# A change to a kernel

A Trainium2 kernel in raw Bass for eight cores. Each change is traced through the code before it is run; then its result is given, and at the end why.

## The inputs

From the reference program:

~~~python
D_MODEL = 2048
BATCH = 8
SEQ = 2048
DEPTH = 1
CHUNK = 64
Q_BLOCK = 128
EPS = 1e-6
MIX_WIDTH = D_MODEL
DA_HEADS = 8
DA_V_DIM = (MIX_WIDTH // 2) // DA_HEADS
DA_QK_DIM = DA_V_DIM // 2
DA_WIDTH = DA_HEADS * DA_V_DIM
DA_QK_WIDTH = DA_HEADS * 2 * DA_QK_DIM
ML_HEADS = 4
ML_HEAD_DIM = (MIX_WIDTH // 2) // ML_HEADS
ML_WIDTH = ML_HEADS * ML_HEAD_DIM
CONV_K = 4
D_FF = 4 * D_MODEL
PLE_DIM = 256
SPLIT_SIZES = (DA_QK_WIDTH, DA_QK_WIDTH, DA_WIDTH,
               ML_WIDTH, ML_WIDTH, ML_WIDTH, ML_WIDTH, ML_HEADS, ML_HEADS,
               D_MODEL, D_MODEL)
IN_COLS = sum(SPLIT_SIZES)
NEG_INF = -1e30
kernel_name = 'hybrid_diffattn_mlstm_block'
def setup_inputs(seed: int = 0) -> dict:
    key = jax.random.key(seed)
    ks = jax.random.split(key, 24)
    f32 = jnp.float32
    def nrm(k, shape, scale):
        return jax.random.normal(k, shape, f32) * scale
    def gain(k, shape):
        return 1.0 + 0.05 * jax.random.normal(k, shape, f32)
    return {
        'x': nrm(ks[0], (BATCH, SEQ, D_MODEL), 1.0),
        'p': nrm(ks[1], (DEPTH, BATCH, SEQ, PLE_DIM), 1.0),
        'g_mix': gain(ks[2], (DEPTH, D_MODEL)),
        'w_in': nrm(ks[3], (DEPTH, D_MODEL, IN_COLS), D_MODEL ** -0.5),
        'conv_w': nrm(ks[4], (DEPTH, CONV_K, 2 * ML_WIDTH), CONV_K ** -0.5),
        'conv_b': nrm(ks[5], (DEPTH, 2 * ML_WIDTH), 0.02),
        'b_i': nrm(ks[6], (DEPTH, ML_HEADS), 0.1) - 1.0,
        'b_f': nrm(ks[7], (DEPTH, ML_HEADS), 0.5) + 3.0,
        'lam_q1': nrm(ks[8], (DEPTH, DA_QK_DIM), 0.1),
        'lam_k1': nrm(ks[9], (DEPTH, DA_QK_DIM), 0.1),
        'lam_q2': nrm(ks[10], (DEPTH, DA_QK_DIM), 0.1),
        'lam_k2': nrm(ks[11], (DEPTH, DA_QK_DIM), 0.1),
        'da_sub_g': gain(ks[12], (DEPTH, DA_V_DIM)),
        'ml_norm_g': gain(ks[13], (DEPTH, ML_WIDTH)),
        'w_pa': nrm(ks[14], (DEPTH, DA_WIDTH, D_MODEL), DA_WIDTH ** -0.5),
        'w_pb': nrm(ks[15], (DEPTH, ML_WIDTH, D_MODEL), ML_WIDTH ** -0.5),
        'w_o': nrm(ks[16], (DEPTH, D_MODEL, D_MODEL), D_MODEL ** -0.5),
        'g_mlp': gain(ks[17], (DEPTH, D_MODEL)),
        'w_up': nrm(ks[18], (DEPTH, D_MODEL, D_FF), D_MODEL ** -0.5),
        'w_down': nrm(ks[19], (DEPTH, D_FF, D_MODEL), D_FF ** -0.5),
        'g_ple': gain(ks[20], (DEPTH, D_MODEL)),
        'w_ple_gate': nrm(ks[21], (DEPTH, D_MODEL, D_MODEL), D_MODEL ** -0.5),
        'w_ple_proj': nrm(ks[22], (DEPTH, PLE_DIM, D_MODEL), PLE_DIM ** -0.5),
        'g_final': gain(ks[23], (D_MODEL,)),
    }
~~~

## The kernel

This version passes the check below. Parts that the changes do not touch are left out, as marked.

~~~python
import math
from contextlib import ExitStack
import numpy as np
import concourse.bass as bass
import concourse.mybir as mybir
from concourse.bass_utils import run_bass_kernel_spmd
F32 = mybir.dt.float32
BF16 = mybir.dt.bfloat16
AF = mybir.ActivationFunctionType
ALU = mybir.AluOpType
AX = mybir.AxisListType
S = 2048
# ... lines 13 to 15 left out
LAMBDA_INIT = 0.8 - 0.6 * math.exp(0.0)
C_AQ, C_AK, C_AV, C_MQ, C_MK, C_MV, C_MO, C_MI, C_MF, C_GA, C_GB = (
# ... lines 18 to 23 stand in the diff
        self.handle = handle
        self.step = step
# ... lines 26 to 28 left out
    def next(self, key):
        self.n += self.step
        assert key not in self.seen, key
        self.seen[key] = self.n
        return self.handle, self.step
    def at(self, key):
        return self.handle, (self.step if self.values is None else self.values[key])
# ... lines 36 to 39 left out
        self.engine = engine
        self.past = {}
    def wait_ge(self, handle, value):
        if self.past.get(handle.name, 0) < value:
            self.past[handle.name] = value
            self.engine.wait_ge(handle, value)
class Counts:
# ... lines 47 to 51 left out
    def __call__(self, name, step=1):
        if name not in self.all:
            handle = self.es.enter_context(self.nc.semaphore(name))
            known = None if self.values is None else self.values.get(name, {})
            self.all[name] = Count(handle, step, known)
        return self.all[name]
    def dma(self, name):
        return self("d_" + name, 16)
    def table(self):
# ... lines 61 to 79 stand in the diff
    rows = []
    def add(key, name, idx):
# ... lines 82 to 88 stand in the diff
            add(("wo", half, b), "w_o", b)
    def mlp(half, c, what):
        for b in range(8):
            add((what, half, c, b), "w_" + what, 8 * c + b)
# ... lines 93 to 109 left out
def fill_groups(h):
    out = []
    if 0 < h < 7:
        out += [(("qk", h + 1, t, n), 3.5) for t in range(4) for n in range(2)]
# ... lines 114 to 129 stand in the diff
    quarters = [(g, q, c / 4) for g, c in groups for q in range(4)]
    out = {name: [] for name, _ in places}
    spent, at = 0.0, 0
    for name, upto in places:
        while at < len(quarters) and spent < total * upto - 1e-9:
            g, q, c = quarters[at]
            out[name].append((g, q))
            spent += c
            at += 1
    for g, q, _ in quarters[at:]:
        out[places[-1][0]].append((g, q))
    return out
def attention_steps():
    steps = []
    for s in range(NU + 3):
        h, i = divmod(s, 16)
        parts = []
# ... lines 147 to 159 left out
        parts.sort(key=lambda p: p[1])
# ... lines 161 to 163 left out
    fill = {}
    for h in range(8):
        places = []
        base = 0.0
        for i in range(16):
            s = 16 * h + i
            parts = steps[s]
# ... lines 171 to 176 left out
def mlstm_steps():
    fill = {}
    for h in range(3):
        places = []
        for c in range(16):
            u = 16 * h + c
# ... lines 183 to 188 stand in the diff
        self.nc = nc
        self.es = es
        self.C = Counts(nc, es, values)
        self.map()
        self.steps = attention_steps()
        self.ml_fill = mlstm_steps()
        self.rows = blocks_table()
        self.slot = {key: s for key, _, _, s, _ in self.rows}
        self.drows = dense_rows()
# ... lines 198 to 201 left out
    def map(self):
        nc = self.nc
        def din(name, shape):
            return nc.dram_tensor(name, list(shape), F32, kind="ExternalInput").ap()
# ... lines 206 to 215 left out
        self.in_lam = din("lam", (1, 256))
        self.in_subg = din("sub_g", (1, 128))
# ... lines 218 to 223 stand in the diff
        Y0 = H0 + 32768
        H1 = Y0 + 32768
        AT = H1 + 32768
        Y1 = AT
        M = Y1 + 32768
        STG = M + 32768
        WO = STG + 16384
        SM = WO + 32768
        T = self.tile
# ... lines 233 to 279 left out
        self.gT = T("gT", STG + 14336, [8, 512], F32)
        self.xs = [T(f"xs{i}", AT + 32768 * i, [128, KC, 512], F32) for i in range(2)]
        self.lamt = T("lamt", Y0, [128, 4, 64], F32)
        self.qT = [T(f"qT{b}", Y0 + 8192 * b, [128, S], BF16) for b in range(2)]
        self.kT = [T(f"kT{b}", Y0 + 8192 * b + 4096, [128, S], BF16) for b in range(2)]
# ... lines 285 to 291 stand in the diff
        self.oa = [T(f"oa{i}", AT + 45056 + 4096 * i, [128, 8, 128], F32) for i in range(2)]
        self.yT = T("yT", AT + 53248, [128, 8, 128], BF16)
        self.ys = [T(f"ys{i}", AT + 55296 + 2048 * i, [128, 1024], BF16) for i in range(2)]
        C0 = AT + 59392
        self.junk = T("junk", AT + 81408, [128, 128], BF16)
# ... lines 297 to 301 left out
        self.gaa = T("gaa", GW + 768, [128, 64], F32)
        self.gA2 = T("gA2", GW + 1024, [64, 2], F32)
# ... lines 304 to 309 stand in the diff
        self.mq = [T(f"mq{b}", Y0 + 8192 * b, [128, 2, S], BF16) for b in range(2)]
        self.mk = [T(f"mk{b}", Y0 + 16384 + 8192 * b, [128, 2, S], BF16) for b in range(2)]
        mo = [AT]
# ... lines 313 to 331 left out
        self.ya = [T("ya0", Y0, [128, 8, 1024], BF16), T("ya1", Y1, [128, 8, 1024], BF16)]
# ... lines 333 to 339 stand in the diff
        self.xo = [T(f"xo{i}", Y1 + 2048 * i, [128, 512], F32) for i in range(4)]
        self.sqacc = T("sqacc", WO + 24576, [128, 2, 512], F32)
        self.rstd = T("rstd", WO + 24576 + 4096, [128, 2, 512], F32)
        self.rt = [T(f"rt{i}", STG + 2048 * i, [128, 512], F32) for i in range(3)]
        self.sq2 = [T("sq20", STG + 6144, [128, 512], F32), T("sq21", STG + 14336, [128, 512], F32)]
# ... lines 345 to 347 left out
        self.pb = [self.es.enter_context(nc.psum_tensor(f"pb{i}", [128, 512], F32))[:, :] for i in range(8)]
# ... lines 349 to 359 left out
    def dview(self, key, a=16, b=256):
# ... lines 361 to 363 left out
        if a.values is not None and key in a.values:
            return a.at(key)
        return v.at(key) if v.values is None or key in v.values else a.at(key)
    def tables(self):
        self.gbank = {}
        ring, k = (0, 1, 2, 3, 6, 7), 0
        self.p0 = []
        for t in range(4):
            gs = [("qk", 0, t, 0), ("qk", 0, t, 1)] + [("v", 0, 4 * t + j) for j in range(4)]
# ... lines 373 to 378 left out
        for h in range(8):
            for g, _ in fill_groups(h):
                self.gbank[g] = 6 + k % 2
                k += 1
        for h in range(1, 4):
# ... lines 384 to 396 stand in the diff
                row = rest.pop(0)
                self.dslot[row[0]] = self.dslot[ev[1]]
                self.after[ev[1]] = row
        self.xlist = [g for g in groups if g[0] == "wo"] + [("h2b", kc, tt) for kc in range(KC) for tt in range(2)]
# ... lines 401 to 406 stand in the diff
        if key[0] == "wo":
            return self.C("dve_dtook").at(key)
        return self.C("dve_norm").at(("m1", key[1], 0) if key[2] == 0 else ("m1", key[1]))
    def dense_events(self):
        out = []
        side = []
        def run(n=1):
            for _ in range(n):
                if side:
                    ev = side.pop(0)
                    if ev:
                        out.append(ev)
# ... lines 419 to 422 left out
        def merge(half):
# ... lines 424 to 435 stand in the diff
                        run()
                out.append(("free", ("pab", half, ng)))
# ... lines 438 to 444 left out
        def up(half, c):
# ... lines 446 to 448 left out
        def pg(half):
# ... lines 450 to 489 left out
    def pe(self, e):
        C, pb, pbb = self.C, self.pb, self.pbb
        w = Waiter(e)
        group, score, wt, pv = C("pe_group"), C("pe_score"), C("pe_wt"), C("pe_pv")
# ... lines 494 to 498 left out
        def quarter(g, q, first=False):
            b = self.gbank[g]
            if q == 0:
                bank(b)
                blk = block_of(g)
                w.wait_ge(*C.dma(f"w{self.slot[blk]}").at(blk))
            wv = self.wview(block_of(g))
            for kc in range(4 * q, 4 * q + 4):
                if first:
                    t = g[2]
                    w.wait_ge(*(C("pool_h") if kc % 4 == 3 else C("dve_h")).at((t, kc)))
# ... lines 510 to 516 stand in the diff
                busy[b] = self.evac(g)
        def gate_tokens(t):
# ... lines 519 to 578 left out
        for s, parts in enumerate(self.steps):
# ... lines 580 to 689 left out
        for ev in self.events:
            if ev[0] == "stat":
                _, job, tt = ev
# ... lines 693 to 700 left out
            ts = slice(512 * tt, 512 * tt + 512)
            ns = slice(128 * (m % 2), 128 * (m % 2) + 128)
            b = self.dindex[g] % 6
            o = bank(b)
# ... lines 705 to 711 stand in the diff
                for kc in range(8):
                    w.wait_ge(*C.dma(f"ry0_{kc}" if half == 0 else "ry1_0").at(0))
                    i = e.matmul(o, lhsT=wv[:, kc, ns], rhs=self.ya[half][:, kc, ts], start=kc == 0, stop=kc == 7)
            if kind == "yb":
# ... lines 716 to 718 left out
            if kind == "wo":
                for kc in range(KC):
                    w.wait_ge(*C("dve_merged").at((half, kc, tt)))
# ... lines 722 to 740 left out
    def dblock(self, g):
        kind, half, m = g[0], g[1], g[-2]
        if kind in ("ya", "yb"):
            return ("pab", half, m // 2)
        if kind == "pp":
            return ("pp", half)
        if kind in ("up", "down"):
# ... lines 748 to 754 stand in the diff
        return self.C("pool_sum").at(last)
    def act(self, e):
        C, pb, pbb = self.C, self.pb, self.pbb
        w = Waiter(e)
        took = C("act_took_group")
        def square_x(t, j):
            w.wait_ge(*(C.dma(f"x{(t % 2) * 4 + j // 2}").at(t) if t else C.dma(f"xf{j}").at(0)))
            dst = self.nacc if j == 0 else self.nsq[j % 2]
# ... lines 763 to 768 left out
            e.activation(out=dst, in_=self.xs[t % 2][:, 2 * j:2 * j + 2, :], func=AF.Square).then_inc(*C("act_xsq").next((t, j)))
        def norm_x(t):
            for kc in range(3, 16, 4):
# ... lines 772 to 775 left out
                e.activation(out=x, in_=x, func=AF.Copy, scale=self.gmix[:, kc:kc + 1]).then_inc(*C("act_xs").next((t, kc)))
# ... lines 777 to 782 left out
            e.activation(out=self.nrs, in_=pb[5], func=AF.Ln, bias=self.cst[:, 0:1], scale=1.0 / D).then_inc(*C("act_ln").next(t))
            w.wait_ge(*C("act_ln").at(t))
            e.activation(out=self.nrs, in_=self.nrs, func=AF.Exp, scale=-0.5).then_inc(*C("act_nrs").next(t))
        def take(g):
            w.wait_ge(*C("pe_group").at(g))
            b = self.gbank[g]
            if g[0] == "qk":
                _, h, t, n = g
# ... lines 791 to 794 left out
                dst = (self.qT if n == 0 else self.kT)[h % 2]
                e.activation(out=dst[:, 512 * t:512 * t + 512], in_=pb[b], func=AF.Copy).then_inc(*took.next(g))
            if g[0] == "v":
                _, p, tb = g
                if p == 1 and tb >= 14:
                    w.wait_ge(*C("dve_gates").at("gaa"))
# ... lines 801 to 806 stand in the diff
            w.wait_ge(*C("dve_taps").at((h, kind, n, t)))
            j = 8 * kind + 4 * n + t
# ... lines 809 to 811 left out
            e.activation(out=self.thb, in_=self.acc[j % 2], func=AF.Tanh, scale=16.0 if kind == 0 else 1.0).then_inc(*C("act_thb").next((h, kind, n, t)))
        def conv_taken(g):
            _, h, kind, n, t = g
            j = 8 * kind + 4 * n + t
            if j:
# ... lines 817 to 822 stand in the diff
            if j >= 2:
                w.wait_ge(*C("dve_conv").at((h, (j - 2) // 8, (j - 2) // 4 % 2, (j - 2) % 4)))
            elif h:
                w.wait_ge(*C("dve_conv").at((h - 1, 1, 1, 3)))
            e.activation(out=acc, in_=raw[:, 3:515], func=AF.Identity, bias=self.convb[:, kcg:kcg + 1], scale=self.convw[:, kcg, 3:4]).then_inc(*C("act_acc").next((h, kind, n, t)))
# ... lines 828 to 855 left out
        def gate_step(k):
            gate = C("act_gates")
            if k == 0:
                w.wait_ge(*C("dve_gates").at("absf"))
                w.wait_ge(*C("pool_const").at("one"))
                e.activation(out=self.gab, in_=self.gab, func=AF.Exp, scale=-1.0).then_inc(*gate.next("gexpf"))
# ... lines 862 to 885 left out
        for s, parts in enumerate(self.steps):
# ... lines 887 to 890 left out
            for part, quarters in parts:
                if part[0] == "E":
# ... lines 893 to 902 left out
                    dst = self.e1[s % 3] if m == 0 else self.e2[s % 2]
# ... lines 904 to 944 left out
        def part_b(u):
# ... lines 946 to 956 left out
            e.activation(out=self.mjunk, in_=psN[:, 0:256], func=AF.Square, scale=self.dmr[u % 2][:, 1:2], accum_out=self.ssm[:, u:u + 1]).then_inc(*C("act_hsq").next(u))
        def part_c(u):
# ... lines 959 to 961 left out
            e.activation(out=self.hmb[u % 2], in_=pb[2 + u % 2][:, 0:256], func=AF.Copy, scale=self.dmr[u % 2][:, 4:5]).then_inc(*C("act_hm").next(u))
        def part_d(u):
            h, c = divmod(u, 16)
            w.wait_ge(*C("pe_yb").at(u))
            if u >= 8:
                w.wait_ge(*C.dma(f"yb{(u // 4) % 2}").at(u // 4 - 2))
            for n in range(2):
                e.activation(out=self.ybs[(u // 4) % 2][:, n, 128 * (c % 4):128 * (c % 4) + 128], in_=pbb[2 + u % 2][:, 128 * n:128 * n + 128],
                             func=AF.Copy, scale=self.mlgc[:, 2 * h + n:2 * h + n + 1]).then_inc(*C("act_yb").next((u, n)))
# ... lines 971 to 986 left out
        dtook, sqr = C("act_dtook"), C("act_dsq")
        ups = pgs = wos = 0
        for ev in self.events:
            if ev[0] == "stat":
                _, job, tt = ev
# ... lines 992 to 995 left out
                e.activation(out=self.rstd[:, tt, :], in_=pb[6 + tt], func=AF.Ln, bias=self.cst[:, 0:1], scale=1.0 / D).then_inc(*C("act_dln").next((job, tt)))
                w.wait_ge(*C("act_dln").at((job, tt)))
                e.activation(out=self.rstd[:, tt, :], in_=self.rstd[:, tt, :], func=AF.Exp, scale=-0.5).then_inc(*C("act_rstd").next((job, tt)))
            if ev[0] != "group":
                continue
            g = ev[1:]
# ... lines 1002 to 1015 stand in the diff
                    w.wait_ge(*C("dve_u").at(self.ulist[ups - 3]))
                else:
                    w.wait_ge(*C("pool_sum").at(("wo", 1, 15, 1)))
                if g == ("up", 1, 1, 0, 0):
                    w.wait_ge(*C("pe_dense").at(("pp", 0, 15, 1)))
                    w.wait_ge(*C("dve_res").at(("pp", 0, 15, 1)))
                e.activation(out=self.rt[ups % 3], in_=o, func=AF.Relu).then_inc(*dtook.next(g))
                ups += 1
            if kind == "pg":
                w.wait_ge(*C("pe_dense").at(g))
# ... lines 1026 to 1029 left out
                e.activation(out=self.tg[pgs % 2], in_=o, func=AF.Tanh, scale=0.5).then_inc(*dtook.next(g))
                pgs += 1
            if kind in ("wo", "pp") or (kind == "down" and g[2] == 3):
                k = self.sqindex[g]
                if kind == "wo":
                    src = self.R[:, m, ts] if half == 0 else self.xo[k % 4]
                    buf, back = self.sq[k % 4], 4
                    w.wait_ge(*C("dve_dtook").at(g))
                if kind == "down":
                    src, buf, back = self.R[:, m, ts], self.sq2[k % 2], 2
                    w.wait_ge(*C("dve_dtook").at(g))
# ... lines 1041 to 1048 left out
                elif m > 2 or (m == 2 and back < 4 and self.sqlist[k - back][-2]):
                    w.wait_ge(*C("pool_sum").at(self.sqlist[k - back]))
# ... lines 1051 to 1053 left out
    def dve(self, e):
        C, pb, pbb = self.C, self.pb, self.pbb
        w = Waiter(e)
        took = C("dve_took_group")
        def add_x(t, j):
# ... lines 1059 to 1061 left out
            e.tensor_tensor(out=self.nacc, in0=self.nacc, in1=self.nsq[j % 2], op=ALU.add).then_inc(*C("dve_nacc").next((t, j)))
# ... lines 1063 to 1071 left out
        def take(g):
            w.wait_ge(*C("pe_group").at(g))
            _, h, t, n = g
# ... lines 1075 to 1079 left out
        def conv_last(h, kind, n, t):
            j = 8 * kind + 4 * n + t
            w.wait_ge(*C("act_thb").at((h, kind, n, t)))
            dst = (self.mq if kind == 0 else self.mk)[h % 2]
            e.scalar_tensor_tensor(out=dst[:, n, 512 * t:512 * t + 512], in0=self.thb, scalar=1.0, in1=self.acc[j % 2], op0=ALU.add,
                                   op1=ALU.mult).then_inc(*C("dve_conv").next((h, kind, n, t)))
        def conv(g):
            _, h, kind, n, t = g
# ... lines 1088 to 1206 left out
        for s, parts in enumerate(self.steps):
# ... lines 1208 to 1247 left out
        def part_b(u):
            h, c = divmod(u, 16)
            idx = 4 * c + h
            if c < 15:
                for n in range(2):
# ... lines 1253 to 1257 left out
                    else:
                        w.wait_ge(*C("dve_state").at((u - 1, n)))
                        e.scalar_tensor_tensor(out=self.cst_[:, n, :], in0=self.cst_[:, n, :], scalar=self.Gd[:, idx:idx + 1], in1=pb[4 + n][:, 0:257],
                                               op0=ALU.mult, op1=ALU.add).then_inc(*C("dve_state").next((u, n)))
# ... lines 1262 to 1271 left out
        def part_c(u):
            w.wait_ge(*C("act_hm").at(u))
            if u >= 2:
                w.wait_ge(*C("pe_yb").at(u - 2))
            e.scalar_tensor_tensor(out=self.ybt[u % 2], in0=self.tho[u % 3], scalar=1.0, in1=self.hmb[u % 2], op0=ALU.add, op1=ALU.mult).then_inc(*C("dve_yb").next(u))
# ... lines 1277 to 1290 stand in the diff
        dtook = C("dve_dtook")
        ups = pgs = 0
        xn = 0
        for ev in self.events:
            if ev[0] == "apply":
                _, job, kc = ev
                w.wait_ge(*C("act_rstd").at((job, 1)))
                dst = self.merged if job[1] == "1" else self.hT[1]
                gn = self.gmlp if job[0] == "m" else self.gple
                if kc == 0 and job != "m0":
                    w.wait_ge(*C("pe_dense").at({"m1": ("wo", 1, 15, 1), "p0": ("down", 0, 3, 15, 1), "p1": ("up", 1, 3, 15, 1)}[job]))
# ... lines 1302 to 1314 left out
            if ev[0] == "final":
                _, half, kc = ev
# ... lines 1317 to 1322 left out
            if ev[0] != "group":
                continue
            g = ev[1:]
            kind, half, m, tt = g[0], g[1], g[-2], g[-1]
# ... lines 1327 to 1341 stand in the diff
                w.wait_ge(*C.dma(f"xs{k % 3}").at(k))
                if half == 0:
                    dst = self.R[:, m, ts]
                else:
                    q = self.sqindex[g]
                    dst = self.xo[q % 4]
# ... lines 1348 to 1350 left out
                e.scalar_tensor_tensor(out=dst, in0=o, scalar=0.5, in1=self.xst[k % 3], op0=ALU.mult, op1=ALU.add).then_inc(*dtook.next(g))
            if kind == "up":
                c = g[2]
                w.wait_ge(*C("act_dtook").at(g))
                if m == 0 and tt == 0:
# ... lines 1356 to 1358 left out
                    else:
                        prev = {(0, 1): ("down", 0, 0), (0, 2): ("down", 0, 1), (0, 3): ("down", 0, 2), (1, 0): ("down", 0, 3),
                                (1, 1): ("pg", 0), (1, 2): ("down", 1, 1), (1, 3): ("down", 1, 2)}[(half, c)]
                        w.wait_ge(*C("pe_dense").at(prev + (15, 1)))
                r = self.rt[ups % 3]
                ups += 1
                e.tensor_tensor(out=self.uT[half == 1 and c == 1][:, m, ts], in0=r, in1=r, op=ALU.mult).then_inc(*C("dve_u").next(g[1:]))
            if kind == "down":
                w.wait_ge(*C("pe_dense").at(g))
                if g[2]:
                    w.wait_ge(*dtook.at(("down", half, g[2] - 1, m, tt)))
# ... lines 1370 to 1372 left out
                e.tensor_tensor(out=r, in0=r, in1=o, op=ALU.add).then_inc(*dtook.next(g))
            if kind == "pp":
                tg = self.tg[pgs % 2]
                pgs += 1
                w.wait_ge(*C("act_dtook").at(("pg",) + g[1:]))
                w.wait_ge(*C("pe_dense").at(g))
                e.scalar_tensor_tensor(out=tg, in0=tg, scalar=1.0, in1=o, op0=ALU.add, op1=ALU.mult).then_inc(*dtook.next(g))
                w.wait_ge(*dtook.at(g))
                r = self.R[:, m, ts]
                e.scalar_tensor_tensor(out=r, in0=tg, scalar=0.5, in1=r, op0=ALU.mult, op1=ALU.add).then_inc(*C("dve_res").next(g))
    def pool(self, e):
        C = self.C
        w = Waiter(e)
        const = C("pool_const")
        def load(key, name, idx, slot, before):
            if before is not None:
                w.wait_ge(*before)
            src = self.W[name] if idx is None else self.W[name][idx]
            dst = self.wts[:, slot, :] if slot < 4 else self.wx[:, slot - 4, :]
            e.dma_start(out=dst, in_=src).then_inc(*C.dma(f"w{slot}").next(key))
        def used(key):
            if key.startswith("qk"):
                return C("pe_group").at(("qk", int(key[2:]), 3, 1))
            if key.startswith("vo"):
                return C("pe_vo").at(16 * int(key[2:]) + 15)
# ... lines 1398 to 1403 stand in the diff
            following.setdefault(before, []).append((key, name, idx, slot))
        def loads_after(key):
            for key2, name, idx, slot in following.get(key, ()):
                load(key2, name, idx, slot, used(key))
        def last_of(g):
            if g[0] == "qk" and g[2:] == (3, 1):
# ... lines 1410 to 1415 stand in the diff
        first = [r for r in self.rows if r[4] is None and r[3] < 4]
# ... lines 1417 to 1439 left out
        def load_first(i):
            key, name, idx, slot, _ = first[i]
# ... lines 1442 to 1451 left out
        for key in ("qk0", "v0", "qk1"):
            loads_after(key)
        for s, parts in enumerate(self.steps):
# ... lines 1455 to 1459 left out
            for part, quarters in parts:
                if part[0] == "P" and (s - 3) % 8 == 7:
                    t = s - 3
                    u8 = t // 8
# ... lines 1464 to 1467 left out
                    if u8 >= 2:
                        w.wait_ge(*C("pool_ts").at((u8 - 2, 7)))
                    e.tensor_scalar(out=rst, in0=ssq, scalar1=1.0 / 128.0, scalar2=EPS, op0=ALU.mult, op1=ALU.add).then_inc(*C("pool_r1").next(u8))
                    w.wait_ge(*C("pool_r1").at(u8))
                    e.tensor_tensor(out=rst, in0=rst, in1=self.mhalf, op=ALU.pow).then_inc(*C("pool_r2").next(u8))
                    e.memset(ssq, 0.0).then_inc(*C("pool_ssq").next(u8))
                    w.wait_ge(*C("pool_r2").at(u8))
                    for j in range(8):
                        e.tensor_scalar(out=self.oa[ob][:, j, :], in0=self.oa[ob][:, j, :], scalar1=rst[:, j:j + 1], scalar2=None,
                                        op0=ALU.mult).then_inc(*C("pool_ts").next((u8, j)))
                    if u8:
                        w.wait_ge(*C("pe_ya").at(u8 - 1))
                    w.wait_ge(*C("dve_small").at("lam"))
                    for j in range(8):
                        w.wait_ge(*C("pool_ts").at((u8, j)))
                        e.tensor_tensor(out=self.yT[:, j, :], in0=self.oa[ob][:, j, :], in1=self.subg, op=ALU.mult).then_inc(*C("pool_yt").next((u8, j)))
# ... lines 1484 to 1501 left out
        def part_b(u):
            dm = self.dmr[u % 2]
            w.wait_ge(*C("act_hsq").at(u))
            e.tensor_scalar(out=dm[:, 2:3], in0=self.ssm[:, u:u + 1], scalar1=1.0 / 256.0, scalar2=EPS, op0=ALU.mult, op1=ALU.add).then_inc(*C("pool_h2").next(u))
# ... lines 1506 to 1510 left out
        for key in ("mv1", "mo1"):
            row = [r for r in self.rows if r[0] == key][0]
            load(key, row[1], row[2], row[3], C("act_ya").at(15))
        part_a(0)
        for u in range(NM):
# ... lines 1516 to 1522 stand in the diff
                if name == "A" and u + 1 < NM:
                    part_a(u + 1)
                    if (u + 1) % 16 == 15:
# ... lines 1526 to 1536 stand in the diff
                key, name, idx = self.after[ev[1]]
                load(key, name, idx, self.dslot[key], C("pe_dense").at(self.lastgroup[ev[1]]))
# ... lines 1539 to 1546 left out
            if g in self.sqindex:
# ... lines 1548 to 1555 left out
                e.tensor_tensor(out=a, in0=a, in1=buf, op=ALU.add).then_inc(*total.next(g))
    def halo(self, e, w, g):
        C = self.C
        _, h, kind, n, t = g
# ... lines 1560 to 1567 left out
        else:
            prev = ("mq", h, (j - 1) // 8, (j - 1) // 4 % 2, (j - 1) % 4)
            w.wait_ge(*C("act_took_group").at(prev))
            e.tensor_copy(out=raw[:, 0:3], in_=old[:, 512:515]).then_inc(*C("pool_halo").next((h, kind, n, t)))
    def sp(self, e):
        C = self.C
# ... lines 1574 to 1593 left out
        e.dma_start(out=self.convb, in_=self.in_convb).then_inc(*C.dma("c4").next(0))
        e.dma_start(out=self.mlgc, in_=self.in_mlg).then_inc(*C.dma("c5").next(0))
# ... lines 1596 to 1610 stand in the diff
        w.wait_ge(*C("pool_hr").at(NM - 1))
        for b in range(2):
            w.wait_ge(*C.dma(f"yb{b}").at(14 + b))
        for h in range(8):
            e.dma_start(out=self.ya[0][:, h, :], in_=self.ya_s[0, :, h, :]).then_inc(*C.dma(f"ry0_{h}").next(0))
        for h in range(4):
            e.dma_start(out=self.yb[0][:, 2 * h:2 * h + 2, :], in_=self.yb_s[0, :, 2 * h:2 * h + 2, :]).then_inc(*C.dma(f"ry0_{8 + h}").next(0))
        e.dma_start(out=self.ya[1], in_=self.ya_s[1]).then_inc(*C.dma("ry1_0").next(0))
        e.dma_start(out=self.yb[1], in_=self.yb_s[1]).then_inc(*C.dma("ry1_1").next(0))
        def x_tile(key):
            k = self.xindex[key]
            if k >= 3:
                w.wait_ge(*self.xtaken(self.xlist[k - 3]))
            if key[0] == "wo":
# ... lines 1625 to 1631 stand in the diff
                q = 32 + 2 * m + tt
# ... lines 1633 to 1641 stand in the diff
                if self.xindex[g] + 2 < 64:
                    x_tile(self.xlist[self.xindex[g] + 2])
                if half == 1:
                    q = self.sqindex[g]
                    w.wait_ge(*C("dve_dtook").at(g))
# ... lines 1647 to 1650 left out
            if ev[0] == "final":
                _, half, kc = ev
# ... lines 1653 to 1730 left out
~~~

## The check

Each version is built for the chip and then run in the instruction-level simulator with its race detector on. The run must end, and the outputs must be finite and agree with the reference within bounds. A version can fail by a data race, a semaphore race, a deadlock, NaN or inf, wrong values, a read of memory that it has not written, or a refusal by the build. The simulator fills memory that was never written with NaN and refuses most reads of bytes that still belong to an earlier tile.

## Change 1, to the kernel above

~~~diff
--- before.py
+++ after.py
@@ -18,6 +18,7 @@
     0, 1024, 2048, 3072, 4096, 5120, 6144, 7168, 7172, 7176, 9224)
 NEG = -1.0e30
 NU = 128
+GATE_HEADS = (0, 1, 3, 5, 6)
 NM = 64
 class Count:
     def __init__(self, handle, step, values):
@@ -61,19 +62,19 @@
         return {name: c.seen for name, c in self.all.items()}
 def blocks_table():
     rows = [
-        ("qk0", "w_in", 0, 0, None), ("v0", "w_in", 8, 1, None), ("qk1", "w_in", 1, 2, None),
-        ("v1", "w_in", 9, 3, None),
-        ("qk2", "w_in", 2, 0, "qk0"), ("qk3", "w_in", 3, 1, "v0"), ("v2", "w_in", 10, 2, "qk1"),
-        ("qk4", "w_in", 4, 3, "v1"), ("qk5", "w_in", 5, 0, "qk2"), ("v3", "w_in", 11, 1, "qk3"),
-        ("qk6", "w_in", 6, 2, "v2"), ("qk7", "w_in", 7, 3, "qk4"),
-        ("mv0", "w_in", 20, 0, "qk5"), ("mo0", "w_in", 21, 1, "v3"),
-        ("mq0", "w_in", 12, 2, "qk6"), ("mk0", "w_in", 13, 3, "qk7"),
+        ("qk0", "w_in", 0, 0, None), ("v0", "w_in", 8, 1, None), ("qk1", "w_in", 1, 2, None), ("v1", "w_in", 9, 3, None),
+        ("g0", "w_in", 28, 0, "qk0"), ("qk2", "w_in", 2, 1, "v0"), ("g1", "w_in", 29, 2, "qk1"), ("qk3", "w_in", 3, 3, "v1"),
+        ("v2", "w_in", 10, 0, "g0"), ("qk4", "w_in", 4, 1, "qk2"), ("g2", "w_in", 30, 2, "g1"), ("qk5", "w_in", 5, 3, "qk3"),
+        ("v3", "w_in", 11, 0, "v2"), ("qk6", "w_in", 6, 1, "qk4"), ("g3", "w_in", 31, 2, "g2"), ("qk7", "w_in", 7, 3, "qk5"),
+        ("g4", "w_in", 32, 0, "v3"),
+        ("mo0", "w_in", 21, 1, "qk6"), ("mq0", "w_in", 12, 2, "g3"), ("mk0", "w_in", 13, 3, "qk7"), ("mv0", "w_in", 20, 0, "g4"),
         ("mq1", "w_in", 14, 2, "mq0"), ("mk1", "w_in", 15, 3, "mk0"),
         ("mv1", "w_in", 22, 4, None), ("mo1", "w_in", 23, 5, None),
         ("mq2", "w_in", 16, 2, "mq1"), ("mk2", "w_in", 17, 3, "mk1"),
         ("mv2", "w_in", 24, 0, "vo0"), ("mo2", "w_in", 25, 1, "vo0"),
         ("mq3", "w_in", 18, 2, "mq2"), ("mk3", "w_in", 19, 3, "mk2"),
         ("mv3", "w_in", 26, 4, "vo1"), ("mo3", "w_in", 27, 5, "vo1"),
+        ("g5", "w_in", 33, 2, "mq3"), ("g6", "w_in", 34, 3, "mk3"), ("g7", "w_in", 35, 2, "g5"),
     ]
     return rows
 def dense_rows():
@@ -82,7 +83,6 @@
         rows.append((key, name, idx))
     for half in range(2):
         for ng in range(8):
-            add(("ga", half, ng), "w_in", 28 + ng)
             add(("gb", half, ng), "w_in", 36 + ng)
             add(("pab", half, ng), "w_pab", ng)
         for b in range(8):
@@ -114,16 +114,20 @@
     if h in (0, 2, 4):
         p = h // 2 + 1
         out += [(("v", p, tb), 1.85) for tb in range(16)]
+    if h in GATE_HEADS:
+        out += gate_groups(GATE_HEADS.index(h))
     if h == 7:
         out += mq_groups(0)
     return out
+def gate_groups(blk):
+    return [(("g", blk, n, t), 3.5) for n in range(2) for t in range(4)]
 def mq_groups(h):
     return [(("mq", h, kind, n, t), 3.5) for kind in range(2) for n in range(2) for t in range(4)]
 def block_of(g):
     if g[0] == "qk":
         return f"qk{g[1]}"
-    if g[0] == "v":
-        return f"v{g[1]}"
+    if g[0] in ("v", "g"):
+        return f"{g[0]}{g[1]}"
     return f"mq{g[1]}" if g[2] == 0 else f"mk{g[1]}"
 def spread(groups, places):
     total = sum(c for _, c in groups)
@@ -183,6 +187,11 @@
             places.append(((u, "A"), min(1.0, (c + 0.4) / 13.0)))
             places.append(((u, "B"), min(1.0, (c + 1.0) / 13.0)))
         fill.update(spread(mq_groups(h + 1), places))
+    places = []
+    for c in range(16):
+        places.append(((48 + c, "A"), (c + 0.4) / 15.0))
+        places.append(((48 + c, "B"), (c + 1.0) / 15.0))
+    fill.update(spread([g for blk in range(len(GATE_HEADS), 8) for g in gate_groups(blk)], places))
     return fill
 class Kernel:
     def __init__(self, nc, es, values):
@@ -218,6 +227,7 @@
         self.out = nc.dram_tensor("out", [D, S], F32, kind="ExternalOutput").ap()
         self.ya_s = nc.dram_tensor("ya_s", [2, 128, 8, 1024], BF16).ap()
         self.yb_s = nc.dram_tensor("yb_s", [2, 128, 8, 1024], BF16).ap()
+        self.ga_s = nc.dram_tensor("ga_s", [16, 128, S], F32).ap()
         self.x1_s = nc.dram_tensor("x1_s", [16, 128, 1024], F32).ap()
         o = 8320
         H0 = o
@@ -285,7 +295,7 @@
         self.vv = [T(f"vv{b}", Y0 + 16384 + 8192 * b, [128, 16, 256], BF16) for b in range(2)]
         self.wgif = T("wgif", Y0 + 31744, [128, 16, 8], BF16)
         self.gtok = T("gtok", Y0 + 32256, [128, 16, 8], F32)
-        self.sb = [T(f"sb{i}", (AT, AT + 8192, AT + 69888)[i], [128, S], F32) for i in range(3)]
+        self.sb = [T(f"sb{i}", (AT, AT + 8192, AT + 70144)[i], [128, S], F32) for i in range(3)]
         self.e1 = [T(f"e1{i}", AT + 16384 + 4096 * i, [128, S], BF16) for i in range(3)]
         self.e2 = [T(f"e2{i}", AT + 28672 + 4096 * i, [128, S], BF16) for i in range(2)]
         self.wT = [T(f"wT{i}", AT + 36864 + 4096 * i, [128, 16, 128], BF16) for i in range(2)]
@@ -304,6 +314,7 @@
         self.grow = T("grow", GW + 1152, [1, 9, 64], F32)
         self.gmp = T("gmp", GW + 3584, [1, 68], F32)
         self.gms = T("gms", GW + 3968, [128, 2, 64], F32)
+        self.gst = [T(f"gst{i}", C0 + 4608 + 2048 * i, [128, 512], F32) for i in range(3)]
         self.raw = [T(f"raw{i}", C0 + 2176 * i, [128, 515], F32) for i in range(2)]
         self.acc = [T(f"acc{i}", C0 + 4352 + 2048 * i, [128, 512], F32) for i in range(2)]
         self.thb = T("thb", C0 + 8448, [128, 512], F32)
@@ -333,7 +344,7 @@
         self.yb = [T("yb0", Y0 + 16384, [128, 8, 1024], BF16), T("yb1", Y1 + 16384, [128, 8, 1024], BF16)]
         self.merged = T("merged", M, [128, KC, 1024], BF16)
         self.R = T("res", H0, [128, KC, 1024], F32)
-        self.tmpA = [T(f"tmpA{i}", STG + 2048 * i, [128, 512], F32) for i in range(2)]
+        self.tmpA = [T(f"tmpA{i}", STG + (0, 2048, 14336)[i], [128, 512], F32) for i in range(3)]
         self.tmpB = [T(f"tmpB{i}", STG + 4096 + 2048 * i, [128, 512], F32) for i in range(2)]
         self.xst = [T(f"xst{i}", STG + 8192 + 2048 * i, [128, 512], F32) for i in range(3)]
         self.sq = [T(f"sq{i}", STG + 2048 * i, [128, 512], F32) for i in range(4)]
@@ -384,13 +395,19 @@
             for g, _ in mq_groups(h):
                 self.gbank[g] = 6 + k % 2
                 k += 1
+        for blk in range(len(GATE_HEADS), 8):
+            for g, _ in gate_groups(blk):
+                self.gbank[g] = 6 + k % 2
+                k += 1
+        self.glist = [g for blk in range(8) for g, _ in gate_groups(blk)]
+        self.gindex = {g: k for k, g in enumerate(self.glist)}
         self.events = self.dense_events()
         groups = [ev[1:] for ev in self.events if ev[0] == "group"]
         self.dindex = {g: k for k, g in enumerate(groups)}
         self.lastgroup = {self.dblock(g): g for g in groups}
         self.dslot, self.after = {}, {}
         rest = list(self.drows)
-        for s in (2, 0, 1):
+        for s in (0, 1, 2):
             self.dslot[rest.pop(0)[0]] = s
         for ev in self.events:
             if ev[0] == "free" and rest:
@@ -401,6 +418,8 @@
         self.xindex = {key: k for k, key in enumerate(self.xlist)}
         self.sqlist = [g for g in groups if g[0] in ("wo", "pp") or (g[0] == "down" and g[2] == 3)]
         self.sqindex = {g: k for k, g in enumerate(self.sqlist)}
+        self.alist = [g for g in groups if g[0] == "ya"]
+        self.aindex = {g: k for k, g in enumerate(self.alist)}
         self.ulist = [g[1:] for g in groups if g[0] == "up"]
         self.pglist = [g for g in groups if g[0] == "pp"]
     def xtaken(self, key):
@@ -424,12 +443,11 @@
             for ng in range(8):
                 for n in range(2):
                     m = 2 * ng + n
-                    for what in ("ga", "gb"):
-                        for tt in range(2):
-                            out.append(("group", what, half, m, tt))
-                            run()
-                        if n == 1:
-                            out.append(("free", (what, half, ng)))
+                    for tt in range(2):
+                        out.append(("group", "gb", half, m, tt))
+                        run()
+                    if n == 1:
+                        out.append(("free", ("gb", half, ng)))
                     for tt in range(2):
                         out.append(("group", "ya", half, m, tt))
                         out.append(("group", "yb", half, m, tt))
@@ -510,7 +528,7 @@
                 if g[0] == "v":
                     i = e.matmul(pb[b][:, 0:256], lhsT=self.hblk(g[2], kc), rhs=wv[:, kc, :], start=kc == 0, stop=kc == 15)
                 else:
-                    n, t = (g[3], g[2]) if g[0] == "qk" else (g[3], g[4])
+                    n, t = {"qk": (g[-1], g[-2])}.get(g[0], (g[-2], g[-1]))
                     i = e.matmul(pb[b], lhsT=wv[:, kc, 128 * n:128 * n + 128], rhs=self.hs(t, kc), start=kc == 0, stop=kc == 15)
             if q == 3:
                 i.then_inc(*group.next(g))
@@ -705,7 +723,7 @@
             blk = self.dblock(g)
             w.wait_ge(*C.dma(f"w{self.dslot[blk]}").at(blk))
             wv = self.dview(blk)
-            if kind in ("ga", "gb"):
+            if kind == "gb":
                 for kc in range(KC):
                     i = e.matmul(o, lhsT=wv[:, kc, ns], rhs=self.hT[half][:, kc, ts], start=kc == 0, stop=kc == 15)
             if kind == "ya":
@@ -748,7 +766,7 @@
             return (kind, half, g[2], m // 2)
         return (kind, half, m // 2)
     def dtook(self, g):
-        return self.C("act_dtook" if g[0] in ("ga", "gb", "up", "pg") else "dve_dtook").at(g)
+        return self.C("act_dtook" if g[0] in ("gb", "up", "pg") else "dve_dtook").at(g)
     def sums(self, job, tt):
         last = {"m0": ("wo", 0, 15, tt), "m1": ("wo", 1, 15, tt), "p0": ("down", 0, 3, 15, tt),
                 "p1": ("down", 1, 3, 15, tt), "f0": ("pp", 0, 15, tt), "f1": ("pp", 1, 15, tt)}[job]
@@ -801,6 +819,11 @@
                 if p >= 2:
                     w.wait_ge(*C("pe_pv").at(16 * (2 * (p - 2) + 1) + 15))
                 e.activation(out=self.vv[p % 2][:, tb, :], in_=pb[b][:, 0:256], func=AF.Copy).then_inc(*took.next(g))
+            if g[0] == "g":
+                q = self.gindex[g]
+                if q >= 3:
+                    w.wait_ge(*C.dma(f"gs{q % 3}").at(q - 3))
+                e.activation(out=self.gst[q % 3], in_=pb[b], func=AF.Tanh, scale=0.5).then_inc(*took.next(g))
             if g[0] == "mq":
                 conv_taken(g)
         def conv_tanh(h, kind, n, t):
@@ -817,6 +840,9 @@
                 conv_tanh(h, (j - 1) // 8, (j - 1) // 4 % 2, (j - 1) % 4)
             raw, acc = self.raw[j % 2], self.acc[j % 2]
             kcg = kind * 8 + h * 2 + n
+            if h == 0 and j == 0:
+                for q in range(8 * len(GATE_HEADS) - 3, 8 * len(GATE_HEADS)):
+                    w.wait_ge(*C.dma(f"gs{q % 3}").at(q))
             w.wait_ge(*C("pool_halo").at((h, kind, n, t)))
             e.activation(out=raw[:, 3:515], in_=pb[self.gbank[g]], func=AF.Copy).then_inc(*took.next(g))
             w.wait_ge(*took.at(g))
@@ -1002,14 +1028,13 @@
             kind, half, m, tt = g[0], g[1], g[-2], g[-1]
             ts = slice(512 * tt, 512 * tt + 512)
             o = pb[self.dindex[g] % 6]
-            if kind in ("ga", "gb"):
+            if kind == "gb":
                 w.wait_ge(*C("pe_dense").at(g))
                 if m:
                     w.wait_ge(*C("dve_merged").at((half, m - 1, tt)))
                 elif half:
                     w.wait_ge(*C("pool_sum").at(("wo", 0, 15, 1)))
-                dst = (self.tmpA if kind == "ga" else self.tmpB)[tt]
-                e.activation(out=dst, in_=o, func=AF.Tanh, scale=0.5).then_inc(*dtook.next(g))
+                e.activation(out=self.tmpB[tt], in_=o, func=AF.Tanh, scale=0.5).then_inc(*dtook.next(g))
             if kind == "up":
                 w.wait_ge(*C("pe_dense").at(g))
                 if ups >= 3:
@@ -1277,14 +1302,14 @@
         part_a(0)
         for u in range(NM + 2):
             for g, q in self.ml_fill.get((u, "A"), ()):
-                if q == 3:
+                if q == 3 and g[0] == "mq":
                     conv(g)
             if u + 1 < NM:
                 part_a(u + 1)
             if 0 <= u - 1 < NM:
                 part_c(u - 1)
             for g, q in self.ml_fill.get((u, "B"), ()):
-                if q == 3:
+                if q == 3 and g[0] == "mq":
                     conv(g)
             if u < NM:
                 part_b(u)
@@ -1327,15 +1352,20 @@
             ts = slice(512 * tt, 512 * tt + 512)
             o = pb[self.dindex[g] % 6]
             if kind in ("ya", "yb"):
-                tmp = (self.tmpA if kind == "ya" else self.tmpB)[tt]
-                w.wait_ge(*C("act_dtook").at(("ga" if kind == "ya" else "gb", half, m, tt)))
+                a = self.aindex[("ya", half, m, tt)]
+                if kind == "ya":
+                    tmp = self.tmpA[a % 3]
+                    w.wait_ge(*C.dma(f"gl{a % 3}").at(a))
+                else:
+                    tmp = self.tmpB[tt]
+                    w.wait_ge(*C("act_dtook").at(("gb", half, m, tt)))
                 w.wait_ge(*C("pe_dense").at(g))
                 e.scalar_tensor_tensor(out=tmp, in0=tmp, scalar=1.0, in1=o, op0=ALU.add, op1=ALU.mult).then_inc(*dtook.next(g))
                 if kind == "yb":
                     w.wait_ge(*dtook.at(g))
                     if half and m == 0 and tt == 0:
                         w.wait_ge(*C("pe_dense").at(("wo", 0, 15, 1)))
-                    e.tensor_tensor(out=self.merged[:, m, ts], in0=self.tmpA[tt], in1=self.tmpB[tt], op=ALU.add).then_inc(*C("dve_merged").next((half, m, tt)))
+                    e.tensor_tensor(out=self.merged[:, m, ts], in0=self.tmpA[a % 3], in1=self.tmpB[tt], op=ALU.add).then_inc(*C("dve_merged").next((half, m, tt)))
             if kind == "wo":
                 k = self.xindex[g]
                 w.wait_ge(*C("pe_dense").at(g))
@@ -1398,6 +1428,8 @@
             if key.startswith("v"):
                 p = int(key[1:])
                 return C("pe_group").at(("v", p, 15))
+            if key.startswith("g"):
+                return C("pe_group").at(("g", int(key[1:]), 1, 3))
             return C("pe_group").at(("mq", int(key[2:]), 0 if key.startswith("mq") else 1, 1, 3))
         following = {}
         for key, name, idx, slot, before in self.rows:
@@ -1410,6 +1442,8 @@
                 return f"qk{g[1]}"
             if g[0] == "v" and g[2] == 15:
                 return f"v{g[1]}"
+            if g[0] == "g" and g[2:] == (1, 3):
+                return f"g{g[1]}"
             if g[0] == "mq" and g[3:] == (1, 3):
                 return ("mq" if g[2] == 0 else "mk") + str(g[1])
             return None
@@ -1516,7 +1550,7 @@
             h, c = divmod(u, 16)
             for name in ("A", "B"):
                 for g, q in self.ml_fill.get((u, name), ()):
-                    if q == 0:
+                    if q == 0 and g[0] == "mq":
                         self.halo(e, w, g)
                     if q == 3 and last_of(g):
                         loads_after(last_of(g))
@@ -1526,11 +1560,11 @@
                         loads_after(f"vo{(u + 1) // 16}")
             part_b(u)
             if u == 16 * 2 + 15:
-                k = self.drows[0]
-                load(k[0], k[1], k[2], 2, used("mq3"))
-                for j in (1, 2):
+                for j in range(2):
                     k = self.drows[j]
                     load(k[0], k[1], k[2], self.dslot[k[0]], used("vo2"))
+        k = self.drows[2]
+        load(k[0], k[1], k[2], self.dslot[k[0]], used("g7"))
         total = C("pool_sum")
         for ev in self.events:
             if ev[0] == "free" and ev[1] in self.after:
@@ -1596,15 +1630,35 @@
         e.dma_start(out=self.bif, in_=self.in_bif, allow_slow_non_contiguous=True).then_inc(*C.dma("c6").next(0))
         load_x(2)
         load_x(3)
-        for u8 in range(16):
+        def store_gate(g):
+            q = self.gindex[g]
+            _, blk, n, t = g
+            w.wait_ge(*C("act_took_group").at(g))
+            e.dma_start(out=self.ga_s[2 * blk + n, :, 512 * t:512 * t + 512], in_=self.gst[q % 3]).then_inc(*C.dma(f"gs{q % 3}").next(q))
+        def store_ya(u8):
             h, half = divmod(u8, 2)
             w.wait_ge(*C("act_ya").at(u8))
             e.dma_start(out=self.ya_s[half, :, h, :], in_=self.ys[u8 % 2]).then_inc(*C.dma(f"ya{u8 % 2}").next(u8))
-        for u4 in range(16):
+        def store_yb(u4):
             h, q = divmod(u4, 4)
             half, q4 = divmod(q, 2)
             w.wait_ge(*C("act_yb").at((4 * u4 + 3, 1)))
             e.dma_start(out=self.yb_s[half, :, 2 * h:2 * h + 2, 512 * q4:512 * q4 + 512], in_=self.ybs[u4 % 2]).then_inc(*C.dma(f"yb{u4 % 2}").next(u4))
+        for s, parts in enumerate(self.steps):
+            for part, quarters in parts:
+                if part[0] == "P" and s >= 15 and (s - 15) % 8 == 0:
+                    store_ya((s - 15) // 8)
+                for g, q in quarters:
+                    if q == 3 and g[0] == "g":
+                        store_gate(g)
+        store_ya(15)
+        for u in range(NM + 2):
+            for name in ("A", "B"):
+                for g, q in self.ml_fill.get((u, name), ()):
+                    if q == 3 and g[0] == "g":
+                        store_gate(g)
+                if name == "A" and u >= 2 and (u - 2) % 4 == 3:
+                    store_yb((u - 2) // 4)
         for b in range(2):
             w.wait_ge(*C.dma(f"ya{b}").at(14 + b))
         w.wait_ge(*C("pe_yb").at(NM - 1))
@@ -1625,7 +1679,7 @@
                 _, half, m, tt = key
                 t0 = 1024 * half + 512 * tt
                 if k == 0:
-                    w.wait_ge(*C("pe_dense").at(("ga", 0, 0, 0)))
+                    w.wait_ge(*C("pe_dense").at(("gb", 0, 0, 0)))
                 src = self.x[128 * m:128 * m + 128, t0:t0 + 512]
             else:
                 _, m, tt = key
@@ -1633,9 +1687,28 @@
                 w.wait_ge(*C.dma(f"xo{q % 4}").at(q))
                 src = self.x1_s[m, :, 512 * tt:512 * tt + 512]
             e.dma_start(out=self.xst[k % 3], in_=src).then_inc(*C.dma(f"xs{k % 3}").next(k))
-        x_tile(self.xlist[0])
-        x_tile(self.xlist[1])
+        def gate_tile(a):
+            _, half, m, tt = self.alist[a]
+            e.dma_start(out=self.tmpA[a % 3], in_=self.ga_s[m, :, 1024 * half + 512 * tt:1024 * half + 512 * tt + 512]).then_inc(*C.dma(f"gl{a % 3}").next(a))
+        for q in range(61, 64):
+            w.wait_ge(*C.dma(f"gs{q % 3}").at(q))
         for ev in self.events:
+            if ev[:2] == ("group", "ya"):
+                a = self.aindex[ev[1:]]
+                if a % 32 == 0:
+                    if a:
+                        w.wait_ge(*C("pool_sum").at(("wo", 0, 15, 1)))
+                    for j in range(3):
+                        gate_tile(a + j)
+                if a % 32 == 3 and a < 32:
+                    x_tile(self.xlist[0])
+                    x_tile(self.xlist[1])
+            if ev[:2] == ("group", "yb"):
+                _, half, m, tt = ev[1:]
+                a = self.aindex[("ya", half, m, tt)]
+                if a % 32 < 29:
+                    w.wait_ge(*C("dve_merged").at((half, m, tt)))
+                    gate_tile(a + 3)
             if ev[:2] == ("group", "wo"):
                 g = ev[1:]
                 _, half, m, tt = g
~~~

### Trace

1. Hunks in order.
 - `GATE_HEADS`, `blocks_table`: g0 to g7 enter slots 0, 2 and 3. `dense_rows` drops `ga`.
 - `fill_groups`, `gate_groups`, `block_of`, `mlstm_steps`: 40 gate groups go into attention, 24 into units 48 to 63.
 - `map`: DRAM `ga_s`, `sb[2]` up by 256 bytes, new `gst[0..2]`, a third `tmpA`.
 - `tables`: banks 6/7 for late gates, `glist`, `alist`, dense slots (0, 1, 2).
 - `dense_events` and PE: `ga` groups removed; n, t lookup for "g".
 - ACT: Tanh into `gst`, waits on `gs`, only `gb` in dense.
 - DVE: `conv` filtered to mq; `ya` reads a DMA-loaded `tmpA[a % 3]` after `gl`.
 - Pool: `used`, `last_of`, halo filter, dense loads into slots 0, 1, 2.
 - SP: `store_gate`, reordered stores, `gate_tile`, x tiles moved.

2. Weight slots. Slot 0 runs qk0, g0, v2, v3, g4, mv0; slot 1 v0, qk2, qk4, qk6, mo0; slot 2 qk1, g1, g2, g3, mq0; slot 3 v1, qk3, qk5, qk7, mk0. Fill order is v1, g0 | qk2, g1 | qk3, v2 | qk4, g2 | qk5, v3 | qk6, g3 | qk7, g4 | mq0. Each row after its slot's first names a predecessor that finishes earlier, and `used` waits for its last group, `("g", blk, 1, 3)` for gates. Late: g5 after mq3, g6 after mk3, g7 after g5. Dense slot 2 waits `used("g7")`. The order closes.

3. PE indices. For ("qk",h,t,n) the lookup gives (n, t). For ("g",blk,n,t) and mq the default `(g[-2], g[-1])` gives (n, t). Shapes are [128,512] into bank 6 or 7, and Tanh on ScalarE may read PSUM. `evac` for a "g" group is in omitted lines.

4. The `gst` ring. `q >= 3` waits `gs{q % 3}` at q−3 before the Tanh; SP waits `act_took_group` at g, then stores and increments. Trips: q=0 writes `gst[0]` freely; q=3 waits gs0 for store 0; q=63 waits gs0 for store 60. Only one store is in flight per semaphore, so the count is sound, as the Trainium skill's DMA page asks. `glist` order equals fill order.

5. Bytes. C0 = AT+59392 and STG = AT+65536, so C0 = STG−6144. `gst` at C0+4608, +6656, +8704, each 2048, is STG−1536..512, STG+512..2560, STG+2560..4608. `sb[2]` now begins at AT+70144 = STG+4608, directly after `gst[2]`, and ends at AT+78336, below `junk` at AT+81408. The gate tile `gms` ends at GW+4480; GW's definition is omitted.

6. Do `gst` and the conv tiles collide? `acc` and `thb` cover C0+4352..10496. On entry to mq0, ACT waits stores 37, 38, 39 (gs1, gs2, gs0), which covers all early stores. Late gates begin at unit 48. The mq3 fill ends by unit 44, and later ACT parts wait on PE and DVE results that follow those conv reads in DVE's strict FIFO. The printed lines support that order.

7. The other end of the late gates: who touches STG−1536..4608 next? `tmpA` = STG, STG+2048, STG+14336; `tmpB` = STG+4096 and STG+6144. `tmpA[0]` and `tmpA[1]` overlap `gst`, and SP waits `for q in range(61, 64)` on gs1, gs2, gs0 before any `gate_tile`. That side is closed.

8. `tmpB[0]` covers STG+4096..6144, and `gst[2]` runs to STG+4608, so 512 bytes are shared. Is the last store out of `gst[2]` finished before ACT writes `tmpB[0]`? That store is q=62 (62 % 3 = 2), group 23 of the 24 late ones, placed near unit 62. ACT itself waits gs2 last in `take` for q=62, at q−3 = 59. Taking q=63 waits gs0 for 60. Neither covers store 62.

9. ACT's first dense write is `e.activation(out=self.tmpB[tt], ...)` for ("gb",0,0,0). Its waits: `pe_dense` at g; `if m` is false; `elif half` is false. So only PE orders it. PE's group waits on the slot load `w0`, which Pool issued after `used("vo2")` at unit 47, on its bank, and reads `hT`. None of these waits on gs2. The gs2 count for 62 is consumed only on SP, whose followers are the `gl` loads, reaching DVE at `ya`, not this ACT write.

10. Can the yb path order it? `part_d(63)` waits `yb1` at 13, a different DMA. The DMA page states that SP-issued DMAs do not complete in FIFO order, so even an earlier or later yb store proves nothing about store 62. The printed ACT lines add gate-store waits in only two places, the ring and mq0's first conv, so the transition to dense has none. The DMA read of `gst[2]` and the ACT write of `tmpB[0]` are unordered.

11. Remaining places. `gate_tile(a + 3)` waits `dve_merged` at tile a, which reads `tmpA[a % 3]` last: closed. At a=32, slots 2, 0, 1 are loaded after `pool_sum` of ("wo",0,15,1), so the overlapping `sq` buffers are drained. In half 0, a=31 is loaded from trip 28, since 28 < 29. The x tiles start at a=3 behind `pe_dense` of the first gb. `sqacc` lies on slot 3 but is used long after g6.

12. The forecast rests on steps 8 to 10: 512 shared bytes, one DMA reader and one ACT writer, with no wait path in the printed lines. In time, the store would usually finish first, so values would likely be right, but a race detector judges order, not luck. The remaining doubt is an unseen wait at ACT's or PE's transition to dense. A data race is expected.

Verdict before the run: it fails with a data race (chance of passing: 14 in 100).

### Result

The version failed with a data race.

~~~text
RaceCondition: Single-core race (core 0)
WRITE(tmpB0_162) without proper synchronization with prior op READ(gst2_122) that updates d_gs2 to 336, but this WRITE only waited on d_gs2 >= 320. The prior op is SDMA packets on HWDGE queue of SP (qSPDynamicHW) engines 0,1,2,3,4,5,6,7,8,9,10,11,12,13,14,15 (#120 on engine 0).
Prior Instruction I-40034 :  SP DMACopy out=[dt.float32@ga_s_set+3933184:[[2048, 128], [1, 512]]] in=[dt.float32@gst2_122_set:[[512, 128], [1, 512]]] queue=qSPDynamicHW mode=Copy oob_is_err=True cce_op=AluOpType.bypass single_packet=False ant_dge_precooked=True  update:S[d_gs2]+=16
Current Instruction I-28952 : ACT Activation out=[dt.float32@tmpB0_162_set:[[512, 128], [1, 512]]] in=[dt.float32@pb0_set:[[512, 128], [1, 512]], 0, 0.5, 0] func=ActivationFunctionType.Tanh  update:S[act_dtook]++1
~~~

## Trying a fix

Steps 8 to 10 found this fault: `tmpB0` is ACT's write for ("gb", 0, 0, 0). `gst2` is read by store 62, the 21st on `d_gs2`, hence 336; 320 is store 59, awaited by the ring. ACT must wait for store 62 before that write.

~~~diff
--- before.py
+++ after.py
@@ -1035,4 +1035,6 @@
                 elif half:
                     w.wait_ge(*C("pool_sum").at(("wo", 0, 15, 1)))
+                if g == ("gb", 0, 0, 0):
+                    w.wait_ge(*C.dma("gs2").at(62))
                 e.activation(out=self.tmpB[tt], in_=o, func=AF.Tanh, scale=0.5).then_inc(*dtook.next(g))
             if kind == "up":
~~~

The wait counts all 21 stores on `d_gs2`, and nothing increments it later. Behind its x loads, SP needs only earlier ACT results to issue store 62, so no cycle forms. `tmpB[1]` shares no bytes with `gst`, and the `tmpA` loads already follow SP's waits for stores 61 to 63. The remaining risk is a fault hidden later in the dense phase, such as the new third `tmpA` or the second half's reloads. Chance of passing: 84 in 100.

The patched version passed the check.

The run confirms that ACT's wait for store 62 cures the fault and that no second fault shows in the simulator; the patched version was not run on a chip. It gives up only the overlap of that store with ACT's first `gb` Tanh and keeps the change whole. The printed lines show no further place to mend. That "SP needs only earlier ACT results" says nothing of the x loads, whose waits are in left-out lines: `load_x` is not printed.

## Why change 1 failed

The Trainium skill's DMA page gives the rule: a DMA is known to be finished only at its full completion count. ACT followed no wait that covers store 62; its last wait on `d_gs2` covered store 59. Before the change these bytes held no gate store's source: `thb` ended there, read by DVE's conv long before dense. A chip has the same missing order: a late store could write Tanh of another gate into `ga_s` (not run; the units left between store 62 and dense make it unlikely).

The trace in hindsight. The forecast was right. Steps 8 and 9 decided it, and both hold. Step 10 goes too far where it says that even a later yb store proves nothing about store 62: within one ring a later packet's write comes after an earlier packet's read, so a wait for the full count of a later DMA spread over the same rings would order the read of `gst[2]`. ACT's wait on `yb1` is for store 13, issued before store 62, so the conclusion of step 10 stands. Step 3 left `evac` open, step 5 `GW`. Step 6 rests partly on left-out lines for the order after the mq3 reads, step 9 on the unprinted bank wait, and step 11 on the unprinted place of weight slot 3 (`sqacc` itself is printed at WO + 24576). Step 7's list of the next writers leaves out `merged`, whose last 1536 bytes lie under `gst[0]`; DVE writes `merged` only after a `gl` load that SP issued behind its waits for stores 61 to 63, so no fault follows from the omission. The failing run settles step 12's doubt about an unseen wait: nothing in ACT's path to dense waited for store 62. The patched version's pass settles, for the simulator only, the doubts in steps 3, 5, 6 and 11.

To carry over. When a staging ring drained by DMA shares bytes with the next phase's buffers, check that each engine which first writes those bytes waits for the ring's last stores itself, or follows something that did, or waits for the full count of a later DMA whose writes follow their reads in every ring they use; the ring's own wait lags by the ring's length, and a wait on another engine covers only what follows from it.
